# A change to a kernel

A Trainium2 kernel in raw Bass. Each change is traced through the code before it is run; then its result is given, and at the end why.

## The inputs

From the reference program:

~~~python
D_MODEL = 1024
BATCH = 1
SEQ = 512
DEPTH = 1
D_RWKV = D_MODEL
RWKV_HEAD = 64
RWKV_HEADS = D_RWKV // RWKV_HEAD
LORA_W = 64
LORA_A = 64
LORA_G = 128
DECAY_SCALE = math.exp(-0.5)
GN_EPS = 64e-5
D_CONV = D_MODEL
CONV_WIDTH = 31
N_EXPERTS = 64
TOP_K = 8
N_GROUPS = 8
TOPK_GROUPS = 4
D_EXPERT = 256
D_SHARED = 256
ROUTED_SCALE = 2.5
MOE_BLOCK = 1024
N_BRANCH = 2
LN_EPS = 1e-5
RW_SPLITS = (D_RWKV, D_RWKV, D_RWKV, LORA_W, LORA_W, LORA_A, LORA_A, LORA_G)
RW_COLS = sum(RW_SPLITS)
P_TOTAL = RW_COLS + 2 * D_CONV + N_BRANCH * D_MODEL
kernel_name = "hybrid_rwkv7_conformer_moe_encoder"
_drawn_inputs = setup_inputs
def setup_inputs(seed: int = 0) -> dict:
    key = jax.random.key(seed)
    ks = iter(jax.random.split(key, 48))
    L, D, E, F, Fs = DEPTH, D_MODEL, N_EXPERTS, D_EXPERT, D_SHARED
    beta = (8.0 * DEPTH) ** -0.25
    nrm = lambda shape, s: jax.random.normal(next(ks), shape, jnp.float32) * s
    uni = lambda shape, lo, hi: jax.random.uniform(next(ks), shape, jnp.float32, lo, hi)
    gain = lambda shape: 1.0 + nrm(shape, 0.05)
    return {
        "x": nrm((BATCH, SEQ, D), 1.0),
        "c": nrm((BATCH, D), 1.0),
        "ada_w": nrm((L, D, 6 * D), 0.5 * D ** -0.5),
        "ada_b": nrm((L, 6 * D), 0.02),
        "w_in": nrm((L, D, P_TOTAL), D ** -0.5),
        "shift_mu": uni((L, 2, RW_COLS), 0.0, 0.5),
        "w0": uni((L, 2, D_RWKV), -5.0, 1.0),
        "w_up": nrm((L, 2, LORA_W, D_RWKV), 0.1),
        "a0": nrm((L, 2, D_RWKV), 0.2),
        "a_up": nrm((L, 2, LORA_A, D_RWKV), 0.5 * LORA_A ** -0.5),
        "g_up": nrm((L, LORA_G, D_RWKV), LORA_G ** -0.5),
        "k_k": 0.85 + nrm((L, D_RWKV), 0.05),
        "k_a": gain((L, D_RWKV)),
        "r_k": nrm((L, RWKV_HEADS, RWKV_HEAD), 0.1),
        "lnx_w": gain((L, D_RWKV)),
        "lnx_b": nrm((L, D_RWKV), 0.02),
        "conv_w": nrm((L, CONV_WIDTH, D_CONV), CONV_WIDTH ** -0.5),
        "conv_b": nrm((L, D_CONV), 0.02),
        "cnorm_w": gain((L, D_CONV)),
        "cnorm_b": nrm((L, D_CONV), 0.02),
        "cpw_w": nrm((L, D_CONV, D), beta * D_CONV ** -0.5),
        "cpw_b": nrm((L, D), 0.02),
        "gate_b": nrm((L, N_BRANCH, D), 0.1),
        "w_o": nrm((L, D, D), beta * D ** -0.5),
        "ln1_w": gain((L, D)),
        "ln1_b": nrm((L, D), 0.02),
        "router_w": nrm((L, D, E), D ** -0.5),
        "router_b": nrm((L, E), 0.01),
        "exp_gate": nrm((L, E, D, F), D ** -0.5),
        "exp_up": nrm((L, E, D, F), D ** -0.5),
        "exp_down": nrm((L, E, F, D), beta * F ** -0.5),
        "sh_gate": nrm((L, D, Fs), D ** -0.5),
        "sh_up": nrm((L, D, Fs), D ** -0.5),
        "sh_down": nrm((L, Fs, D), beta * Fs ** -0.5),
        "ln2_w": gain((L, D)),
        "ln2_b": nrm((L, D), 0.02),
    }
def setup_inputs(seed=0):
    import zlib
    import numpy as np
    out = dict(_drawn_inputs(seed))
    spreads = {}
    factors = {'lnx_b': 2.804, 'conv_b': 2.867, 'cnorm_b': 3.016, 'ln2_b': 2.943, 'cnorm_w': 2.823}
    for name, (base, spread) in spreads.items():
        noise = np.random.default_rng([zlib.crc32(name.encode()), seed]).standard_normal(out[name].shape)
        drawn = base * np.exp(spread * noise) if base else spread * noise
        out[name] = __import__('jax').numpy.asarray(drawn.astype(out[name].dtype))
    for name, factor in factors.items():
        out[name] = (out[name] * factor).astype(out[name].dtype)
    return out
~~~

## The kernel

This version passes the check below. Parts that the changes do not touch are left out, as marked.

~~~python
from contextlib import ExitStack
import math
import concourse.bass as bass
from concourse import mybir
F32 = mybir.dt.float32
I32 = mybir.dt.int32
F32R = mybir.dt.float32r
ALU = mybir.AluOpType
ACT = mybir.ActivationFunctionType
AX_X = mybir.AxisListType.X
P = 128
T = 512
# ... lines 13 to 22 left out
def hold(pool, sem, value, held):
    pool.wait_ge(sem, value)
    pool.sem_inc(held, 1)
class Chain:
    def __init__(self, eng, sem, held=None):
        self.eng, self.sem, self.n, self.trip, self.held = eng, sem, 0, 0, held
# ... lines 29 to 33 left out
    def mark(self, ins):
        ins.then_inc(self.sem, 1)
        self.n += 1
    def wait(self, but=0):
        if self.held is None:
            self.eng.wait_ge(self.sem, self.trip + self.n - but)
        else:
            hold(self.eng, self.sem, self.trip + self.n, self.held)
# ... lines 42 to 44 left out
class Scope:
# ... lines 46 to 55 left out
    def sem(self, name):
        self.sems.append(self.nc.alloc_semaphore(f"{self.stage}_{name}"))
        return self.sems[-1]
HD = 64
C = 64
LEVELS = 6
MASKS = {"mlow": (LEVELS - 1, C // 2), "mup": (LEVELS - 1, C // 2), "mg": (2, 2, C), "side": (2,), "eye": (C,),
         "sum64": (P,), "mean64": (P,), "cmask": (T,)}
def scan_masks(nc, g, ch, mlow, mup, mg):
# ... lines 65 to 68 left out
    def same_block(ap, b, lo_half=0, half=None):
        size = 2 * b if half is None else b
# ... lines 71 to 94 left out
    half, below = C // 2, LEVELS - 1
    for name, wide in (("mlow", mlow), ("mup", mup)):
        narrow = g[name]
        ch(nc.gpsimd.tensor_tensor(narrow[:], wide[:, 0:below, 0:half], wide[:, 0:below, half:C], ALU.add))
        for at in (C, C + half):
            ch(nc.gpsimd.tensor_tensor(narrow[:], narrow[:], wide[:, 0:below, at:at + half], ALU.add))
    ch(nc.gpsimd.tensor_tensor(g["mg"][:].rearrange("p d n c -> p (d n) c"), mg[:].rearrange("p d n c -> p (d n) c")[:, :, 0:C],
                               mg[:].rearrange("p d n c -> p (d n) c")[:, :, C:P], ALU.add))
    ch(nc.gpsimd.tensor_tensor(g["side"][:, 0:1], mup[:, below, half:half + 1], mup[:, below, C + half:C + half + 1], ALU.add))
# ... lines 104 to 108 left out
def modulation_and_norm(nc, g, x, c, ada_w, ada_b, shift_mu, conv_w, conv_b, cnorm_w, cnorm_b, cpw_b, gate_b,
                        w0, a0, k_k, k_a, r_k, lnx_w, lnx_b, w_in):
    with ExitStack() as ctx:
# ... lines 112 to 134 left out
        part_done = s.sem("part_done")
        tp = [s.ps(f"tp{i}") for i in range(4)]
        x_in, c_in, w_high = s.sem("x_in"), s.sem("c_in"), s.sem("w_high")
        w_pre = [s.sem(f"w_pre{n}") for n in range(RAW)]
        mod_cols, tp_high, col_done = s.sem("mod_cols"), s.sem("tp_high"), s.sem("col_done")
        aw_in = [s.sem(f"aw_in{i}") for i in range(NG)]
        silu_done, mod_done, var_done, std_done, xn_done, tp_done, tp_used, dve, masks = (s.sem(n) for n in (
            "silu_done mod_done var_done std_done xn_done tp_done tp_used dve masks".split()))
        rows_in, rows_turned, rows_read = s.sem("rows_in"), s.sem("rows_turned"), s.sem("rows_read")
# ... lines 144 to 240 left out
        def _(v):
# ... lines 242 to 246 left out
            v.sem_inc(rows_read, 1)
# ... lines 248 to 257 left out
            v.sem_inc(rows_read, 1)
# ... lines 259 to 280 left out
            def u_of(h):
                cs = slice(4 * h, 4 * h + 4)
# ... lines 283 to 334 left out
def projections_and_conv(nc, g, ada_w, ada_b, w_in, cpw_w, w_up, a_up):
    with ExitStack() as ctx:
# ... lines 337 to 364 left out
        w_at = [s.sem(f"w_at{i}") for i in range(RAW)]
        aw_at = [s.sem(f"aw_at{i}") for i in range(2)]
        stored = [s.sem(f"stored{i}") for i in range(N_ST)]
        taken = [s.sem(f"taken{i}") for i in range(BANKS_P)]
# ... lines 369 to 371 left out
        S = {n: s.sem(n) for n in names}
# ... lines 373 to 436 left out
        def _(pool):
# ... lines 438 to 440 left out
            def decay_and_rate(d):
                pool.wait_ge(S["th"], 2 * d + 2)
                ch(nc.gpsimd.tensor_scalar(tw[d], tw[d], -DS / 2, -DS / 2, ALU.mult, ALU.add))
                pool.sem_inc(S["logw"], 1)
# ... lines 445 to 467 left out
        def _(pe):
# ... lines 469 to 511 left out
            def low_rank(d):
# ... lines 513 to 519 left out
                for h in range(2):
                    ts = slice(h * T // 2, (h + 1) * T // 2)
# ... lines 522 to 643 left out
        def _(v):
# ... lines 645 to 651 left out
            def evict(n):
# ... lines 653 to 658 left out
                elif kind in RKV or kind == "lora":
                    tile = slice(TILE0[kind] + i, TILE0[kind] + i + 1)
# ... lines 661 to 669 left out
            def taps(count):
                for _ in range(count):
# ... lines 672 to 696 left out
            def scan(d):
                v.wait_ge(S["logw"], d + 1)
                r = slice(None) if d == 0 else slice(None, None, -1)
# ... lines 700 to 742 left out
def constants(nc, g):
    with ExitStack() as ctx:
        s = Scope(nc, ctx, "const")
        ms, done = s.sem("ms"), s.sem("done")
# ... lines 747 to 769 left out
HEADS = [slice(h * HD, (h + 1) * HD) for h in range(2)]
# ... lines 771 to 786 left out
class BankPlan:
    def __init__(self):
        self.place, self.behind, self.keys = {}, {}, []
        self.holder, self.age, self.count, self.clock = [None] * N_BANKS, [0] * N_BANKS, [0] * N_BANKS, 0
# ... lines 791 to 794 left out
    def take(self, key):
# ... lines 796 to 798 left out
        self.place[key] = (b, n, self.count[b])
        self.behind[key] = [k for k in dict.fromkeys(self.holder[b:b + n]) if k is not None]
        self.keys.append(key)
        self.count[b] += 1
        for i in range(b, b + n):
            self.holder[i], self.age[i] = key, self.clock
def rwkv(nc, g, w_up, a_up, g_up):
    plan = BankPlan()
    with ExitStack() as ctx:
# ... lines 808 to 841 left out
        full = [s.sem(f"full{i}") for i in range(N_BANKS)]
        free = [s.sem(f"free{i}") for i in range(N_BANKS)]
# ... lines 844 to 846 left out
        S = {n: s.sem(n) for n in names}
        in_ready, wst_ready = ([s.sem(f"{n}{i}") for i in range(2)] for n in ("in_ready", "wst_ready"))
        fin_ready = [s.sem(f"fin_ready{i}") for i in range(3)]
# ... lines 850 to 861 left out
        def after(eng, sem, count):
            if count > 0:
                eng.wait_ge(sem, count)
# ... lines 865 to 878 left out
        def _(sp):
            sp.sem_inc(in_ready[0], 48)
            sp.sem_inc(wst_ready[0], 64)
            def load_inputs(p):
                after(sp, S["bon_done"], p - 1)
# ... lines 884 to 896 left out
            def load_fin(p):
                after(sp, S["merged"], p - 2)
# ... lines 899 to 924 left out
        def _(pool):
# ... lines 926 to 935 left out
            def rates(q):
# ... lines 937 to 945 left out
                pool.sem_inc(S["rated"], 1)
# ... lines 947 to 961 left out
            def norms(p):
# ... lines 963 to 967 left out
                pool.sem_inc(S["normed"], 1)
# ... lines 969 to 1010 left out
            def level_masks():
# ... lines 1012 to 1025 left out
                pool.sem_inc(S["masks"], 1)
            for done in ("logw", "rated", "edone", "kb_ready", "qr_ready"):
                pool.sem_inc(S[done], 2)
            for done in ("rkk", "normed"):
                pool.sem_inc(S[done], 1)
# ... lines 1031 to 1052 left out
        def _(pe):
# ... lines 1054 to 1065 left out
            def column(m):
                return slice(MID + m * C, MID + (m + 1) * C)
            tflat = tbank[:].rearrange("p b t -> p (b t)")
            def low_rank(q):
# ... lines 1070 to 1074 left out
                for h in range(2):
                    ts = slice(h * T // 2, (h + 1) * T // 2)
# ... lines 1077 to 1114 left out
            def turn(name, J):
# ... lines 1116 to 1123 left out
                for i in range(QUAD):
                    ns = slice(2 * i, 2 * i + 2)
# ... lines 1126 to 1139 left out
            def load_start(J):
# ... lines 1141 to 1144 left out
                after(pe, S["tt_ready"], STEPS * J)
# ... lines 1146 to 1194 left out
            def value_sums(J, at):
# ... lines 1196 to 1198 left out
                if at == 0:
# ... lines 1200 to 1202 left out
                    after(pe, S["y_full"], J)
                    if d == 0:
                        after(pe, S["y_read"], J // 2)
# ... lines 1206 to 1208 left out
                for i in range(QUAD):
                    for h in range(2):
                        n, c = QUAD * h + i, 2 * i + of_y
                        cs, ks = slice(c * C, (c + 1) * C), HEADS[of_y]
                        ins = add(ybank[HEADS[h], cs], Vtm[ks, n], MKs[d][ks, n, 1], d == 0 and at == 0 and i == 0)
                    for h in range(2):
# ... lines 1215 to 1217 left out
                        cs, ks = slice(c * C, (c + 1) * C), HEADS[of_s]
# ... lines 1219 to 1221 left out
            def applied_sums(J, at):
# ... lines 1223 to 1230 left out
                for i in range(QUAD):
                    for h in range(2):
                        n, m, c = QUAD * h + i, slot(h, i), 2 * i + of_y
                        cs, ks = slice(c * C, (c + 1) * C), HEADS[of_y]
                        ins = add(ybank[HEADS[h], cs], AC[ks, m, 1], RBs[d][ks, n, 0], False)
                    for h in range(2):
# ... lines 1237 to 1239 left out
                        cs, ks = slice(c * C, (c + 1) * C), HEADS[of_s]
                        ins = add(sbank[HEADS[h], cs], RBs[d][ks, n, 1], AC[ks, m, 1], False)
                ins.then_inc(S["ys_done" if at == 0 else "s_full"], 1)
            def state(J, n):
# ... lines 1244 to 1246 left out
                cs = slice(c * C, (c + 1) * C)
                if n == 1:
                    wait_read(pe, "PR", J)
                    pe.sem_inc(S["ys_done"], 1)
# ... lines 1251 to 1330 left out
        def _(act):
# ... lines 1332 to 1340 left out
            def tanh_parts(q):
# ... lines 1342 to 1350 left out
                act.sem_inc(S["th"], 1)
# ... lines 1352 to 1402 left out
            def deviation_root(p):
                if pair(p):
                    after(act, S["scaled"], p)
# ... lines 1406 to 1436 left out
            def copy_k(J):
                if job(J):
                    o = wait_full(act, "TK", J)
                    after(act, S["ys_done"], 4 * J - 2)
                    now_read(nc.scalar.activation(Kt[:].rearrange("p (h i) t -> p h i t", h=2), by_head(o), ACT.Copy), "TK", J)
            def copy_v(J):
                if job(J):
                    o = wait_full(act, "TV", J)
                    after(act, S["ys_done"], 4 * J - 2)
# ... lines 1446 to 1448 left out
            def copy_bonus(p):
                if pair(p):
                    after(act, S["merged"], p - 2)
                    now_read(nc.scalar.activation(bon[p % 3][:], wait_full(act, "BO", 2 * p), ACT.Copy), "BO", 2 * p)
            def copy_gate(p):
                if pair(p):
                    after(act, S["merged"], p - 2)
                    now_read(nc.scalar.activation(gbuf[p % 3][:], wait_full(act, "G", 2 * p), ACT.Copy), "G", 2 * p)
            for done in ("th", "exps"):
                act.sem_inc(S[done], 2)
            for done in ("kk_done", "kk_sq"):
                act.sem_inc(S[done], 1)
# ... lines 1461 to 1510 left out
        def _(v):
            ch = Chain(v, S["vchain"])
            v.sem_inc(S["kk_rn"], 4)
            v.sem_inc(S["scanned"], 2)
# ... lines 1515 to 1518 left out
            def norm_inverse(p, quarter):
                if pair(p, 1):
                    ch.wait()
                    cs = slice(quarter * P, (quarter + 1) * P)
                    nc.vector.reciprocal(nrm[:, cs], nrm[:, cs]).then_inc(S["kk_rn"], 1)
            def inverse_deviation(p, quarter):
                if pair(p):
                    wait_read(v, "VAR", 2 * p)
                    cs = slice(quarter * P, (quarter + 1) * P)
                    ch.mark(nc.vector.reciprocal(rstd[:, cs], rstd[:, cs]))
            def scan(q):
                if job(q, 2):
                    v.wait_ge(S["logw"], q + 1)
                    v.wait_ge(S["exps"], q)
                    r = slice(None) if q % 2 == 0 else slice(None, None, -1)
# ... lines 1534 to 1537 left out
            def start_of(q):
                if job(q):
                    o = wait_full(v, "GB", q)[:, :, 0:MID].rearrange("p h (b t) -> p h b t", b=2)
                    to = T0s[q % 2][:].rearrange("p (b h i) t -> p h b (i t)", b=2, h=2)
                    after(v, S["t_full"], STEPS * (q - 2) + 1)
# ... lines 1543 to 1549 left out
            def b_keys(q):
                if job(q):
                    o = wait_full(v, "GB", q)[:, :, MID:].rearrange("p h (i t) -> p h i t", i=QUAD)
                    after(v, S["s_full"], 7 * (q - 2) + 1)
# ... lines 1554 to 1565 left out
            def mask(J, j):
                if job(J):
                    o = wait_full(v, f"O{j}", J)
                    if j == 1:
                        after(v, S["t_full"], STEPS * J)
# ... lines 1571 to 1580 left out
            def read_states(J):
# ... lines 1582 to 1585 left out
                after(v, S["y_full"], J)
# ... lines 1587 to 1596 left out
            def centre(p):
                if pair(p):
# ... lines 1599 to 1601 left out
                    v.sem_inc(S["cent"], 1)
            def merge(p, part):
# ... lines 1604 to 1606 left out
                if part == 0:
                    after(v, S["merged"], p)
# ... lines 1609 to 1676 left out
MAX_BLOCKS = (T * TOP_K - E) // P + E
SLOTS = 2
TRIPS = (MAX_BLOCKS - 1) // 2
# ... lines 1680 to 1682 left out
NO_ROW = 65536
# ... lines 1684 to 1688 left out
def mix_and_route(nc, g, x, w_o, ln1_w, ln1_b, router_w, router_b, sh_gate, sh_up, sh_down):
    with ExitStack() as ctx:
# ... lines 1691 to 1716 left out
        before = s.sb("before", [P, P])
# ... lines 1718 to 1729 left out
        (u2_normed, scaled, x_in, rows_in, sh_in, mixed, mix_read, var1, std1, u2_ready, tp_done, tp_read, u2_out, cols_set,
         rt_in, h_done, gate_read, up_read, shd_in, sh_silu, logit, score, sel_done, dve, consts, a_ready,
         pos_done, pos_read, cnt_done, nb_ready, ci_done, m_ready, eb_done, x1_out, pc, acc_sem, row1) = (s.sem(n) for n in (
# ... lines 1733 to 1735 left out
        wo_in = [s.sem(f"wo_in{k}") for k in range(KC)]
# ... lines 1737 to 1757 left out
        def _(pool):
# ... lines 1759 to 1772 left out
            for n, step in ((0, 1), (GCOLS, TOP_K)):
# ... lines 1774 to 1777 left out
                nc.gpsimd.memset(cols[:, :, n + 2], -float(NO_ROW)).then_inc(cols_set, 1)
            pool.wait_ge(cols_set, 7)
            nc.gpsimd.tensor_copy(g["place"][:], place[:]).then_inc(consts, 1)
            for q in range(SLOTS):
# ... lines 1782 to 1788 left out
        def _(pe):
# ... lines 1790 to 1823 left out
            pe.wait_ge(consts, 4 + SLOTS)
# ... lines 1825 to 1853 left out
        def _(v):
# ... lines 1855 to 1867 left out
            for t in range(TT):
                v.wait_ge(mixed, t + 1)
                for h in range(2):
                    hs_ = slice(h * 512, (h + 1) * 512)
# ... lines 1872 to 1883 left out
                nc.vector.tensor_copy(u2T[:, 4 * h:4 * h + 4, t * P:(t + 1) * P],
                                      bank[n % 2][:].rearrange("p (k t) -> p k t", k=4)).then_inc(tp_read, 1)
            v.wait_ge(rt_in, 32)
            v.wait_ge(consts, 4 + SLOTS)
            for t in range(TT):
                v.wait_ge(score, t + 1)
                ch(nc.vector.tensor_tensor(sel[:, t], sc[:, t], rb[:], ALU.add))
                for q in range(GROUPS):
                    ch.mark(nc.vector.max(m8[:, t, q], sel[:, t, q * PER_GROUP:(q + 1) * PER_GROUP]))
                ch.wait()
                ch(nc.vector.tensor_tensor(gsx[:, t, 4:12], m8[:, t, :, 0], m8[:, t, :, 1], ALU.add))
                ch(nc.vector.max(t8[:, t], gsx[:, t]))
                ch(nc.vector.match_replace(gr[:, t], t8[:, t], gsx[:, t], -BIG))
                ch(nc.vector.tensor_scalar(gr[:, t], gr[:, t], -BIG / 2, -BIG, ALU.is_gt, ALU.mult))
                gv = gr[:, t, 4:12].unsqueeze(2).broadcast_to([P, GROUPS, PER_GROUP])
                ch(nc.vector.tensor_tensor(sel[:, t].rearrange("p (q n) -> p q n", q=GROUPS),
                                           sel[:, t].rearrange("p (q n) -> p q n", q=GROUPS), gv, ALU.add))
                ch(nc.vector.max(t8[:, t], sel[:, t]))
                ch(nc.vector.match_replace(er[:, t], t8[:, t], sel[:, t], -3e38))
                ch(nc.vector.tensor_scalar(A[:, t], er[:, t], -2e38, None, ALU.is_lt))
                v.sem_inc(a_ready, 1)
                ch(nc.vector.tensor_tensor(wgt[:, t], sc[:, t], A[:, t], ALU.mult))
                ch(nc.vector.tensor_reduce(ws[:, t:t + 1], wgt[:, t], AX_X, ALU.add))
                ch(nc.vector.reciprocal(ws[:, t:t + 1], ws[:, t:t + 1]))
                ch.mark(nc.vector.tensor_scalar(wgt[:, t], wgt[:, t], ws[:, t:t + 1], ROUTED_SCALE, ALU.mult, ALU.mult))
                ch.mark(nc.vector.tensor_tensor_scan(rk[:, t], ones[:, 0:E], A[:, t], 0.0, ALU.mult, ALU.add))
            def shared_product(f):
                v.wait_ge(h_done, 2 * f + 2)
                v.wait_ge(sh_silu, f + 1)
                nc.vector.tensor_tensor(hT[:, f], hs[:, f], bank[5 + 2 * f][:], ALU.mult).then_inc(up_read, 1)
            v.wait_ge(mixed, TT)
            shared_product(0)
            v.wait_ge(cnt_done, 1)
            for j in range(3):
                ch.mark(nc.vector.tensor_scalar(cnt[:, j:j + 1], bank[2][0:E, 0:1], float(P * (j + 1)), None, ALU.is_gt))
            ch.wait()
            ch(nc.vector.tensor_reduce(nb[:], cnt[:], AX_X, ALU.add))
            v.sem_inc(nb_ready, 1)
            for t in range(TT):
                v.wait_ge(pos_done, TT)
                nc.vector.scalar_tensor_tensor(g["pos"][:, :, t], bank[3][:, t * E:(t + 1) * E], 1.0, A[:, t],
                                               ALU.add, ALU.mult).then_inc(pos_read, 1)
            def own(c):
                return g["own"][:, :, :, c].rearrange("p e t -> p t e")
            ch.mark(nc.vector.tensor_tensor(own(0), rk[:], A[:], ALU.subtract))
            ch(nc.vector.tensor_copy(own(1), wgt[:]))
            ch(nc.vector.tensor_tensor(rest[:], wgt[:], own(1), ALU.subtract))
            ch(nc.vector.tensor_copy(own(2), rest[:]))
            ch.mark(nc.vector.tensor_tensor(own(3), rest[:], own(2), ALU.subtract))
            ch.mark(nc.vector.memset(g["c0"][:, 0:E], 0.0))
            ch(nc.vector.tensor_copy(g["table"][0:1, 0:E], iob[0:1]))
            v.wait_ge(ci_done, 1)
            ch(nc.vector.tensor_copy(ci[:], bank[0][0:E, 0:1]))
            ch.mark(nc.vector.tensor_scalar(M[:], iob[:, 0:OVER], ci[:], None, ALU.is_ge))
            ch(nc.vector.tensor_scalar(nbr[:], ones[0:E], nb[:], None, ALU.mult))
            v.sem_inc(m_ready, 1)
            shared_product(1)
            v.wait_ge(eb_done, 1)
            ch.mark(nc.vector.tensor_scalar(g["table"][0:1, E:NBT], bank[1][0:1, 0:OVER], float(E - 1), None, ALU.min))
            ch.mark(nc.vector.tensor_scalar(g["table"][0:1, NBT:NBT + 1], bank[1][0:1, P:P + 1], float(E - 1), None, ALU.add))
            ch(nc.vector.tensor_tensor(g["c0"][:, E:NBT], place[:, 0:OVER], bank[1][:, E:E + OVER], ALU.subtract))
            ch(nc.vector.tensor_scalar(g["c0"][:, E:NBT], g["c0"][:, E:NBT], float(P), None, ALU.mult))
def moe(nc, g, exp_gate, exp_up, exp_down, ln2_w, ln2_b):
    with ExitStack() as ctx:
        s = Scope(nc, ctx, "moe")
        raw = [s.sb(f"raw{p}", [P, 2, KC, F_EXP]) for p in range(SLOTS)]
        w_hi = [s.sb(f"w_hi{p}", [P, KC, 2, F_EXP], F32R) for p in range(SLOTS)]
        w_lo = [s.sb(f"w_lo{p}", [P, KC, 2, F_EXP], F32R) for p in range(SLOTS)]
        wd = [s.sb(f"wd{p}", [P, 2, D]) for p in range(SLOTS)]
        xg = [s.sb(f"xg{p}", [P, D]) for p in range(SLOTS)]
        x_hi, x_lo = (s.sb(n, [P, KC, P], F32R) for n in ("x_hi", "x_lo"))
        S_ = s.sb("S", [P, TT, P], BF16)
        pos = s.sb("pos", [P, TT])
        hs, hm = s.sb("hs", [P, F_EXP]), s.sb("hm", [P, F_EXP])
        hT = s.sb("hT", [P, 2, P])
        y = [s.sb(f"y{p}", [P, D]) for p in range(SLOTS)]
        val = s.sb("val", [P, NBT, GRP])
        idx = [s.sb(f"idx{p}", [P, 1], I32) for p in range(SLOTS)]
        sidx = [s.sb(f"sidx{p}", [P, 1], I32) for p in range(SLOTS)]
        pH = s.ps("pH")
# ... lines 1964 to 1971 stand in the diff
             "h_turned h_read d_done y0_read y1_read dch held rows_in").split())
        block = ctx.enter_context(nc.Block())
        def count(eng):
            return eng.value_load(g["table"][0:1, NBT:NBT + 1], min_val=E - 1, max_val=MAX_BLOCKS - 1)
        def expert(eng, b):
            return bass.ds(eng.value_load(g["table"][0:1, bass.ds(b, 1)], min_val=0, max_val=E - 1), 1)
        def blocks(eng, first, body, last):
            m = count(eng)
            first()
            with eng.Fori(0, TRIPS) as i:
                with eng.If(2 * i + 1 < m):
                    body(2 * i + 1, 1, i)
                    body(2 * i + 2, 0, i + 1)
            half = m // 2
            last(2 * half + 1, half)
            return half + 1
        @block.sync
        def _(sp):
            def load_up(b, p, e):
                sp.dma_start(raw[p][:, 0], exp_gate[0, e].rearrange("a (p k) f -> p (a k) f", p=P)).then_inc(g_in[p], 16)
                sp.dma_start(raw[p][:, 1], exp_up[0, e].rearrange("a (p k) f -> p (a k) f", p=P)).then_inc(u_in[p], 16)
            def load_down(b, p, e):
# ... lines 1994 to 2015 stand in the diff
            def gather(b, q):
                hold(pool, i_ready, b + 1, held)
                pool.indirect_dma_start(out=xg[q][:], out_offset=None, in_=g["u2d"][:],
                                        in_offset=bass.IndirectOffsetOnAxis(ap=idx[q][:, 0:1], axis=0),
                                        bounds_check=T - 1, oob_is_err=False).then_inc(gathered[q], 16)
# ... lines 2021 to 2036 stand in the diff
                hold(pool, x_turned, 4, held)
                gather(3, 1)
            def body(b, p, i):
                hold(pool, x_turned, 2 * b + 4, held)
                gather(b + 3, 1 - p)
                scatter(b - 1, 1 - p, i + (p - 1))
            def last(b, i):
# ... lines 2044 to 2049 stand in the diff
            pool.wait_ge(u_in[0], 16 * (half + 1))
        @block.tensor
        def _(pe):
            hm3 = hm[:].rearrange("t (p c) -> t c p", c=2)
            def indices(b, q):
                pe.wait_ge(s_built, b + 1)
                for t in range(TT):
                    ins = nc.tensor.matmul(pI[:, 0:GRP * GCOLS], S_[:, t], g["rhs"][:, q, t], start=(t == 0), stop=(t == TT - 1))
                ins.then_inc(i_done, 1)
            def turn_x(b, q, n):
                pe.wait_ge(gathered[q], 16 * (n + 1))
                x3 = xg[q][:].rearrange("t (p k) -> t k p", k=KC)
                for h in range(2):
                    for k in range(4):
                        ins = nc.tensor.transpose(pX[h][:, k * P:(k + 1) * P], x3[:, 4 * h + k], g["ident"][:])
                    ins.then_inc(x_turned, 1)
            def hidden(b, p):
                pe.wait_ge(x_split, 2 * b + 2)
                pe.wait_ge(hm_done, b + 1)
                for k in range(KC):
                    if k % 2 == 0:
                        pe.wait_ge(w_split, 4 * b + k // 2 + 1)
                    for n, (a, w) in enumerate(((x_hi, w_hi), (x_hi, w_lo), (x_lo, w_hi))):
                        ins = nc.tensor.matmul(pH[:], a[:, k], w[p][:, k].rearrange("p w f -> p (w f)"),
                                               start=(k == 0 and n == 0), stop=(k == KC - 1 and n == 2))
                ins.then_inc(h_done, 1)
            def down(b, q, n):
                pe.wait_ge(h_read, b + 1)
                pe.wait_ge(d_in[q], 16 * (n + 1))
                for h, used in ((0, y0_read), (1, y1_read)):
                    pe.wait_ge(used, b + 1)
                    for f in range(2):
                        ins = nc.tensor.matmul(pY[h][:], hT[:, f], wd[q][:, f, h * 512:(h + 1) * 512], start=(f == 0), stop=(f == 1))
                    ins.then_inc(d_done, 1)
            def turn_hidden(b):
                pe.wait_ge(hm_done, b + 2)
# ... lines 2086 to 2093 stand in the diff
                indices(b, b % 2)
            turn_x(0, 0, 0)
            def first():
                hidden(0, 0)
                pe.wait_ge(i_ready, 3)
                indices(3, 1)
                turn_x(1, 1, 0)
                turn_hidden(0)
            def body(b, p, i):
                hidden(b, p)
                pe.wait_ge(i_ready, b + 3)
                indices(b + 3, 1 - p)
                turn_x(b + 1, 1 - p, i + p)
                down(b - 1, 1 - p, i + (p - 1))
                turn_hidden(b)
            def last(b, i):
                hidden(b, 1)
                down(b - 1, 0, i)
                turn_hidden(b)
                down(b, 1, i)
            blocks(pe, first, body, last)
        @block.scalar
        def _(act):
            def high(b, p, n):
                act.wait_ge(g_in[p], 16 * (n + 1))
                act.wait_ge(u_in[p], 16 * (n + 1))
                for c in range(4):
                    ks = slice(2 * c, 2 * c + 2)
                    nc.scalar.activation(w_hi[p][:, ks].rearrange("p k w f -> p w k f"), raw[p][:, :, ks], ACT.Copy) \
                       .then_inc(w_high, 1)
            def read_x(b):
                for h in range(2):
                    act.wait_ge(x_turned, 2 * b + h + 1)
                    nc.scalar.activation(x_hi[:, 4 * h:4 * h + 4], pX[h][:].rearrange("p (k t) -> p k t", k=4), ACT.Copy) \
                       .then_inc(x_high, 1)
            def silu(b):
                act.wait_ge(h_done, b + 1)
                nc.scalar.activation(hs[:], pH[:, 0:F_EXP], ACT.Silu).then_inc(silu_done, 1)
            def read_hidden(b):
# ... lines 2133 to 2141 stand in the diff
            def first():
                high(1, 1, 0)
                silu(0)
                read_x(1)
                read_hidden(0)
            def body(b, p, i):
                high(b + 1, 1 - p, i + p)
                silu(b)
                read_x(b + 1)
                read_y(b - 1, 1 - p, i + (p - 1))
                read_hidden(b)
            def last(b, i):
                silu(b)
                read_y(b - 1, 0, i)
                read_hidden(b)
                read_y(b, 1, i)
            blocks(act, first, body, last)
        @block.vector
        def _(v):
            ch = Chain(v, dch)
            def match(b, q):
                e = expert(v, b)
                ch.mark(nc.vector.tensor_copy(g["rhs"][:, q, :, FIRST_OWN:FIRST_OWN + OWN], g["own"][:, e].rearrange("p a t c -> p (a t) c")))
                ch(nc.vector.tensor_scalar(pos[:], g["pos"][:, e].rearrange("p a t -> p (a t)"),
                                           g["c0"][:, bass.ds(b, 1)], None, ALU.subtract))
                for t in range(TT):
                    ins = nc.vector.tensor_scalar(S_[:, t], g["place"][:], pos[:, t:t + 1], None, ALU.is_equal)
                    if t < TT - 1:
                        ch.mark(ins)
                ch.wait()
                ins.then_inc(s_built, 1)
            def rows(b, q):
                v.wait_ge(i_done, b + 1)
                ch(nc.vector.tensor_reduce(val[:, bass.ds(b, 1)].rearrange("p a c -> p (a c)"), pI[:, 0:GRP * GCOLS].rearrange("p (a c) -> p a c", a=GRP), AX_X, ALU.add))
                nc.vector.tensor_scalar(idx[q][:], val[:, bass.ds(b, 1), 0], float(NO_ROW), None, ALU.add).then_inc(i_ready, 1)
            def low(b, p):
                for c in range(4):
                    ks = slice(2 * c, 2 * c + 2)
                    v.wait_ge(w_high, 4 * b + c + 1)
                    nc.vector.tensor_tensor(w_lo[p][:, ks].rearrange("p k w f -> p w k f"), raw[p][:, :, ks],
                                            w_hi[p][:, ks].rearrange("p k w f -> p w k f").bitcast(F32), ALU.subtract) \
                      .then_inc(w_split, 1)
            def x_low(b):
                for h in range(2):
                    v.wait_ge(x_high, 2 * b + h + 1)
                    nc.vector.tensor_tensor(x_lo[:, 4 * h:4 * h + 4], pX[h][:].rearrange("p (k t) -> p k t", k=4),
                                            x_hi[:, 4 * h:4 * h + 4].bitcast(F32), ALU.subtract).then_inc(x_split, 1)
            def product(b):
# ... lines 2190 to 2197 stand in the diff
                match(b, b)
                rows(b, b)
            match(2, 0)
            low(0, 0)
            x_low(0)
            rows(2, 0)
            def first():
                match(3, 1)
                low(1, 1)
                product(0)
                x_low(1)
                rows(3, 1)
            def body(b, p, i):
                ch.enter(b - 1, 7)
                match(b + 3, 1 - p)
                low(b + 1, 1 - p)
                product(b)
                x_low(b + 1)
                rows(b + 3, 1 - p)
                read_y(b - 1, 1 - p, i + (p - 1))
                assert ch.n - ch.start == ch.length, ch.n - ch.start
                ch.n = ch.start
            def last(b, i):
                ch.enter(b - 1, 7)
                product(b)
                read_y(b - 1, 0, i)
                read_y(b, 1, i)
                v.wait_ge(y1_read, b + 2)
            blocks(v, first, body, last)
            v.wait_ge(rows_in, 48)
            nc.vector.tensor_scalar(g["last_rows"][:, 0], g["last_rows"][:, 0], 1.0, None, ALU.add)
def last_norm(nc, g, out):
    with ExitStack() as ctx:
        s = Scope(nc, ctx, "last")
        rows = g["last_rows"]
        yb = s.sb("yb", [P, TT, TOP_K, D])
        acc = s.sb("acc", [P, TT, D])
        st = s.sb("st", [P, TT, 2, 6])
        mv = s.sb("mv", [P, TT, 2])
        rstd, shift = s.sb("rstd", [P, TT]), s.sb("shift", [P, TT])
        bank = [s.ps(f"bank{i}") for i in range(8)]
        (normed, scaled, last_ready, var_done, std_done, ready, out_ready, stored, dve, summed, paired) = (s.sem(n) for n in (
            "normed scaled last_ready var_done std_done ready out_ready stored dve summed paired").split())
        yb_in = [s.sem(f"yb_in{n}") for n in range(2 * TT)]
        block = ctx.enter_context(nc.Block())
        @block.sync
        def _(sp):
            y3 = g["ybuf"].rearrange("(t k) d -> t k d", k=TOP_K)
            for t in range(TT):
                sp.dma_start(yb[:, t, ON_PE:], y3[t * P:(t + 1) * P, ON_PE:]).then_inc(yb_in[2 * t + 1], 16)
                sp.dma_start(yb[:, t, 0:ON_PE], y3[t * P:(t + 1) * P, 0:ON_PE]).then_inc(yb_in[2 * t], 16)
            for t in range(TT):
                if t < TT - 1:
                    sp.wait_ge(out_ready, t + 1)
                else:
                    sp.wait_ge(last_ready, 1)
                sp.dma_start(out[0, t * P:(t + 1) * P], acc[:, t]).then_inc(stored, 16)
            sp.wait_ge(stored, 16 * TT)
        @block.tensor
        def _(pe):
            for t in range(TT):
                for h in range(2):
                    for f in range(2):
                        nc.tensor.matmul(bank[2 * t + h][:], g["u1T"][:, f, t * P:(t + 1) * P],
                                         g["shd"][:, f, h * 512:(h + 1) * 512], start=(f == 0), stop=False)
            for t in range(TT):
                pe.wait_ge(yb_in[2 * t], 16)
                for h in range(2):
                    for k in range(ON_PE):
                        ins = nc.tensor.matmul(bank[2 * t + h][:], g["ident"][:], yb[:, t, k, h * 512:(h + 1) * 512],
                                               start=False, stop=(k == ON_PE - 1))
                    ins.then_inc(summed, 1)
        @block.scalar
        def _(act):
            for t in range(TT):
                act.wait_ge(var_done, t + 1)
                nc.scalar.activation(rstd[:, t:t + 1], mv[:, t, 1:2], ACT.Sqrt, bias=g["eps"][:, 0:1]).then_inc(std_done, 1)
                act.wait_ge(ready, t + 1)
                nc.scalar.activation(acc[:, t], acc[:, t], ACT.Identity, scale=rstd[:, t:t + 1], bias=shift[:, t:t + 1]) \
                  .then_inc(normed, 1)
        @block.vector
        def _(v):
            ch = Chain(v, dve)
            for t in range(TT):
# ... lines 2282 to 2287 left out
                for h in range(2):
                    v.wait_ge(summed, 2 * t + h + 1)
                    hs = slice(h * 512, (h + 1) * 512)
# ... lines 2291 to 2322 left out
def hybrid_encoder_layer(nc, a, out):
    with ExitStack() as ctx:
# ... lines 2325 to 2370 left out
        g["rhs"] = sb("rhs", [P, SLOTS, TT, GRP * GCOLS], BF16)
# ... lines 2372 to 2392 left out
~~~

## The check

Each version is built for the chip and then run in the instruction-level simulator with its race detector on. The run must end, and the outputs must be finite and agree with the reference within bounds. A version can fail by a data race, a semaphore race, a deadlock, NaN or inf, wrong values, a read of memory that it has not written, or a refusal by the build. The simulator fills memory that was never written with NaN and refuses most reads of bytes that still belong to an earlier tile. The race detector takes semaphore waits and drains, with what follows from them, as order. Queue order serves between TensorE's matmuls and transposes, except in the row-tile case below; on another engine it does not order a compute instruction's write after an earlier compute instruction's read, whatever the distance. It also counts as data races, when nothing orders them, two engines on one PSUM bank and 32-partition quadrant, reads included; two matmuls from different row tiles of one tiling mode into one bank and quadrant; and two Pool instructions in which different Q7 cores both read or both write the same 16 partitions, the cores being counted from each operand's start partition. A wait on an engine's compute instruction covers its earlier compute instructions. Most reads of SBUF or PSUM bytes last written under another tensor's name are refused, padding included.

## Change 1, to the kernel above

~~~diff
--- before.py
+++ after.py
@@ -1964,8 +1964,8 @@
         pX = [s.ps(f"pX{h}") for h in range(2)]
         pY = [s.ps(f"pY{h}") for h in range(2)]
         pT, pI = s.ps("pT"), s.ps("pI")
-        g_in, u_in, d_in, gathered, scattered, y_free = ([s.sem(f"{n}{p}") for p in range(SLOTS)] for n in (
-            "g_in", "u_in", "d_in", "gathered", "scattered", "y_free"))
+        g_in, u_in, d_in, gathered, scattered = ([s.sem(f"{n}{p}") for p in range(SLOTS)] for n in (
+            "g_in", "u_in", "d_in", "gathered", "scattered"))
         (s_built, i_done, i_ready, x_zero, x_turned, x_high, x_split, w_high, w_split, h_done, silu_done, hm_done,
          h_turned, h_read, d_done, y0_read, y1_read, dch, held, rows_in) = (s.sem(n) for n in (
              "s_built i_done i_ready x_zero x_turned x_high x_split w_high w_split h_done silu_done hm_done "
@@ -1994,22 +1994,24 @@
                 sp.dma_start(wd[p][:], exp_down[0, e].rearrange("a (p c) d -> p (a c) d", p=P)).then_inc(d_in[p], 16)
             for b in range(2):
                 load_up(b, b, slice(b, b + 1))
-                load_down(b, b, slice(b, b + 1))
+            m = count(sp)
+            def body(b, p):
+                ahead, now = expert(sp, b + 2), expert(sp, b)
+                sp.wait_ge(w_split, 4 * b + 4)
+                load_up(b + 2, p, ahead)
+                sp.wait_ge(d_done, 2 * b + 2)
+                load_down(b, p, now)
+            with sp.Fori(0, TRIPS) as i:
+                with sp.If(2 * i + 1 < m):
+                    body(2 * i, 0)
+                    body(2 * i + 1, 1)
+            half = m // 2
+            for p in range(2):
+                b = 2 * half + p
+                sp.wait_ge(d_done, 2 * b + 2)
+                load_down(b, p, expert(sp, b))
             for n, vec in enumerate((g["mod"][0][5 * D:6 * D], ln2_w[0], ln2_b[0])):
                 sp.dma_start(g["last_rows"][:, n], row_of(vec)).then_inc(rows_in, 16)
-            m = count(sp)
-            sp.wait_ge(w_split, 4)
-            load_up(2, 0, slice(2, 3))
-            def body(b, p, after):
-                e, following = expert(sp, b), expert(sp, b + 1)
-                sp.wait_ge(w_split, 4 * b)
-                load_up(b + 1, 1 - p, following)
-                sp.wait_ge(d_done, 2 * after)
-                load_down(b, p, e)
-            with sp.Fori(0, TRIPS) as i:
-                with sp.If(2 * i + 1 < m):
-                    body(2 * i + 2, 0, 2 * i + 1)
-                    body(2 * i + 3, 1, 2 * i + 2)
             sp.wait_ge(rows_in, 48)
         @block.gpsimd
         def _(pool):
@@ -2021,16 +2023,22 @@
             def scatter(b, q, n):
                 hold(pool, y0_read, b + 2, held)
                 hold(pool, y1_read, b + 2, held)
+                put(q)
+            def put(q):
                 pool.indirect_dma_start(out=g["ybuf"][:], out_offset=bass.IndirectOffsetOnAxis(ap=sidx[q][:, 0:1], axis=0),
                                         in_=y[q][:], in_offset=None, bounds_check=T * TOP_K - 1, oob_is_err=False) \
                     .then_inc(scattered[q], 16)
-                hold(pool, scattered[q], 16 * (n + 1), held)
-                pool.sem_inc(y_free[q], 1)
             for q in range(SLOTS):
                 nc.gpsimd.memset(xg[q][:], 0.0).then_inc(x_zero, 1)
             pool.wait_ge(x_zero, SLOTS)
             for q in range(SLOTS):
                 gather(q, q)
+            for q in range(SLOTS):
+                nc.gpsimd.memset(sidx[q][:], NO_ROW).then_inc(x_zero, 1)
+                nc.gpsimd.memset(y[q][:], 0.0).then_inc(x_zero, 1)
+            pool.wait_ge(x_zero, 3 * SLOTS)
+            for q in range(SLOTS):
+                put(q)
             hold(pool, x_turned, 2, held)
             gather(2, 0)
             def first():
@@ -2044,6 +2052,8 @@
                 scatter(b - 1, 0, i)
                 scatter(b, 1, i)
             half = blocks(pool, first, body, last)
+            for q in range(SLOTS):
+                hold(pool, scattered[q], 16 * half + 16, held)
             pool.wait_ge(gathered[0], 16 * (half + 1))
             pool.wait_ge(gathered[1], 16 * (half + 1))
             pool.wait_ge(g_in[0], 16 * (half + 1))
@@ -2086,8 +2096,9 @@
                 for f in range(2):
                     ins = nc.tensor.transpose(pT[:, f * P:(f + 1) * P], hm3[:, f], g["ident"][:])
                 ins.then_inc(h_turned, 1)
-            for sem in (hm_done, y0_read, y1_read, *y_free):
+            for sem in (hm_done, y0_read, y1_read):
                 pe.sem_inc(sem, 1)
+            pe.sem_inc(d_done, 4)
             for b in range(3):
                 if b > 0:
                     pe.wait_ge(i_ready, b)
@@ -2133,9 +2144,9 @@
                 act.wait_ge(h_turned, b + 1)
                 nc.scalar.activation(hT[:], pT[:, 0:2 * P].rearrange("p (f t) -> p f t", f=2), ACT.Copy).then_inc(h_read, 1)
             def read_y(b, q, n):
-                act.wait_ge(d_done, 2 * b + 1)
+                act.wait_ge(d_done, 2 * b + 5)
                 act.wait_ge(i_ready, b + 1)
-                act.wait_ge(y_free[q], n + 1)
+                act.wait_ge(scattered[q], 16 * n + 16)
                 nc.scalar.activation(y[q][:, 0:512], pY[0][:], ACT.Copy, scale=val[:, bass.ds(b, 1), 2]).then_inc(y0_read, 1)
             high(0, 0, 0)
             read_x(0)
@@ -2190,8 +2201,8 @@
                 v.wait_ge(silu_done, b + 1)
                 nc.vector.tensor_tensor(hm[:], hs[:], pH[:, F_EXP:2 * F_EXP], ALU.mult).then_inc(hm_done, 1)
             def read_y(b, q, n):
-                v.wait_ge(y_free[q], n + 1)
-                v.wait_ge(d_done, 2 * b + 2)
+                v.wait_ge(scattered[q], 16 * n + 16)
+                v.wait_ge(d_done, 2 * b + 6)
                 ch.mark(nc.vector.tensor_scalar(sidx[q][:], val[:, bass.ds(b, 1), 1], float(NO_ROW), None, ALU.add))
                 nc.vector.tensor_scalar(y[q][:, 512:D], pY[1][:], val[:, bass.ds(b, 1), 2], None, ALU.mult).then_inc(y1_read, 1)
             for b in range(2):
~~~

### Trace

1. The diff, hunk by hunk.
   - Hunk 1 drops the semaphore pair `y_free`. `g_in`, `u_in`, `d_in`, `gathered` and `scattered` stay.
   - Hunk 2 rewrites the SP stream. Only `load_up` of blocks 0 and 1 comes first, then a loop of `body(b, p)` that loads up-weights two ahead and down-weights of the present block, then two trailing `load_down` calls. The `last_rows` loads move behind them. It touches `raw`, `wd`, `g_in`, `u_in`, `d_in`, and waits on `w_split` and `d_done`.
   - Hunk 3 (Pool) splits `scatter` into waits plus `put(q)`, drops the wait on `scattered` and the `y_free` increment, and adds memsets of `sidx[q]` and `y[q]` with two initial `put` calls.
   - Hunk 4 (Pool tail) adds waits on `scattered[q]` at `16 * half + 16`.
   - Hunk 5 (PE) drops the `y_free` increments and adds `pe.sem_inc(d_done, 4)`.
   - Hunks 6 and 7 (ACT, DVE `read_y`) raise the `d_done` thresholds by 4 and replace `y_free` by `scattered[q]` at `16 * n + 16`.

2. Trip counts. With H = m // 2, the SP loop runs for every i with `2 * i + 1 < m`. For m = 63 that is i = 0..30, which is 31 trips = H. For m = 64, i = 0..31, 32 trips = H. MAX_BLOCKS is 4032 // 128 + 64 = 95, so TRIPS = 47; m = 94 gives i up to 46, 47 trips. The loop holds exactly H trips in every case, and the other engines end with `last(2 * half + 1, half)`, so blocks 0 to 2H+1 are processed.

3. `d_done` offset. PE adds 4 first, then 2 per `down`. After `down(0)` to `down(k)` the value is 4 + 2(k+1). ACT waits 2b+5, the first half of `down(b)`: for b = 0, 5. DVE waits 2b+6: for b = 0, 6, the second half. SP waits 2b+2 before `load_down(b)`: b = 0 needs 2 and b = 1 needs 4, both met by the initial 4; b = 2 needs 6, so `down(0)` has finished reading `wd[0]`. For b = 10, 22 = 4 + 18, `down(8)` finished. The slot is free each time. Does `down(b)` find its weights? It waits `d_in[q]` at 16(n+1) with n = b // 2, and `load_down(b)` is load number b // 2 + 1 of its slot. The loop covers 0..2H-1 and the tail covers 2H and 2H+1. Closed.

4. `raw` reuse. `load_up(b + 2, p, ahead)` follows `sp.wait_ge(w_split, 4 * b + 4)`, that is all four parts of `low(b)`. Each `low` part waits on `w_high`, so ACT's reads of `raw[p]` are also before it. No overwrite of a live slot. Could SP stall the pipeline in a circle? In SP `body(2)`, `w_split` 12 needs `low(2)`, whose raw data was loaded in `body(0)`; before that SP's `d_done` waits are for `down(-1)`-like values already supplied by the 4. In general, `load_up(b + 2)` comes after a wait for `down(b-3)`, while `high(b + 2)` belongs to trip b+1. No circle in the steady state.

5. `scattered` protocol. The two initial `put` calls bring each `scattered[q]` to 16. `read_y(0, 0, 0)` waits 16, `read_y(2, 0, 1)` waits 32, which needs the put of block 0. The next put on a slot is issued only after `y0_read` and `y1_read` at b+2, and both readers pass their `scattered` wait before incrementing those. So neither `y` nor `sidx` is overwritten under a DMA, and no later increment can meet an earlier wait. The memsets raise `x_zero` by 4 to 6 = `3 * SLOTS` before the puts. `sidx` holds 65536, above the bound 4095, with `oob_is_err=False`, so no row is addressed in `ybuf`. Closed.

6. Pool tail, `scattered`. What is `half` there? `half = blocks(pool, first, body, last)`, and `blocks` ends with `return half + 1`. So Pool's `half` is H+1, not H. The new wait is 16(H+1) + 16 = 16(H+2). Each slot has one initial put, and scatters of H+1 blocks (slot 0: 0, 2, ..., 2H; slot 1: 1, ..., 2H+1). The total is 16(H+2). It matches and confirms the meaning of `half`.

7. Pool tail, `gathered`. `pool.wait_ge(gathered[0], 16 * (half + 1))` is 16(H+2). Slot 0 gathers: 0, 2, then b+3 for b = 2i+1 in the body, i.e. 4 up to 2H+2, which is H+2. Slot 1: 1, 3, then up to 2H+3, also H+2. It matches.

8. Pool tail, `g_in` and `u_in`. The unchanged lines are `pool.wait_ge(g_in[0], 16 * (half + 1))` and `pool.wait_ge(u_in[0], 16 * (half + 1))`, both 16(H+2). Before the change slot 0 received `load_up` of 0, of 2 ahead of the loop, and of 2i+4 in each trip: blocks 0, 2, ..., 2H+2, which is H+2 loads. After the change slot 0 receives `load_up(0, ...)` and `load_up(b + 2, 0, ...)` with b = 2i, i = 0..H-1: blocks 0, 2, ..., 2H, which is H+1 loads. So `g_in[0]` ends at 16(H+1), 16 below the wait. For m = 63: 32 loads give 512, while the wait asks for 528.

9. Can another increment fill the gap? `g_in` and `u_in` are incremented only in `load_up`, called only from the SP block: twice before the loop and once per `body`. The tail loop `for p in range(2)` calls only `load_down`. The semaphores are per-slot, so slot 1 loads do not help. The count is short by 16 for any m, even m with H at its maximum of 47. Pool therefore never leaves the wait on `g_in[0]`.

10. Remaining places. ACT's `high` goes up to block 2H+1 with n = H, waiting 16(H+1), which is met, so the compute streams finish. `rows_in` is raised by SP after its tail loads, and DVE waits 48 at its end; SP's tail needs `down(2H-1)`, at 4H+4, which does not depend on `rows_in`. No other hang and no earlier race shows in the printed lines.

11. Forecast. The buffer, PSUM and semaphore protocols introduced by the change hold. The speculative extra load of block 2H+2 is gone, but the Pool's closing waits still count it. That wait is unsatisfiable on every schedule, so the kernel hangs at the end of the MoE stage.

Verdict before the run: it deadlocks (chance of passing: 3 in 100).

### Result

The version deadlocked.

~~~text
DeadlockException: Deadlock detected!
simulate(): machine quiescent with 5 timeline(s) still parked — deadlock:
  The program has branches, so an instruction said to be still to come may never run.
  Core 0: PL is stuck at I-14905 (EventSemaphore): moe_g_in0 (Sem100) is 544 and must be >= 560. Everything found on this core that adds to it has run; SP I-14639 (DMACopy, kernel.py:1991) is the last in program order.
  Core 0: DVE is stuck at I-15908 (EventSemaphore, just after kernel.py:2239): barrier_Pool_Activation_PE_DVE_SP_release (Sem97) is 0 and must be >= 1. PL I-15913 (EventSemaphore, just before kernel.py:50) would add 4, but comes 4 instructions after I-14905, where PL is stuck; 3 more instructions would add to it.
  Core 0: ACT is stuck at I-15904 (EventSemaphore, just after kernel.py:2150): barrier_Pool_Activation_PE_DVE_SP_release (Sem97) is 0 and must be >= 1. PL I-15913 (EventSemaphore, just before kernel.py:50) would add 4, but comes 4 instructions after I-14905, where PL is stuck; 3 more instructions would add to it.
  Core 0: SP is stuck at I-15910 (EventSemaphore, just after kernel.py:2014): barrier_Pool_Activation_PE_DVE_SP_release (Sem97) is 0 and must be >= 1. PL I-15913 (EventSemaphore, just before kernel.py:50) would add 4, but comes 4 instructions after I-14905, where PL is stuck; 3 more instructions would add to it.
  ... the rest is left out
~~~

## Trying a fix

Steps 8 and 9 found this fault. PL is parked on `moe_g_in0` at 544, needing 560: 34 loads of slot 0 against 35 waited for, so Pool's `half` is 34. The repair makes both closing counts, `g_in[0]` and the same slip in `u_in[0]`, equal `16 * half`.

~~~diff
--- before.py
+++ after.py
@@ -2057,6 +2057,6 @@
             pool.wait_ge(gathered[0], 16 * (half + 1))
             pool.wait_ge(gathered[1], 16 * (half + 1))
-            pool.wait_ge(g_in[0], 16 * (half + 1))
-            pool.wait_ge(u_in[0], 16 * (half + 1))
+            pool.wait_ge(g_in[0], 16 * half)
+            pool.wait_ge(u_in[0], 16 * half)
         @block.tensor
         def _(pe):
~~~

Slot 0 gets one load before the SP loop and one per trip, so both semaphores end at 16 times Pool's `half`, 544 in this run. Pool then reaches the barrier where the other engines stand. No memory or count is added. The remaining risk is a fault that the hang hid; the messages show none, so passing is likely. Chance of passing: 86 in 100.

The patched version passed the check.

The run shows that both closing waits are now met and shows no second fault, the unserialised puts into `ybuf` included; the patched version was not run on a chip. The patch cures the fault and gives up nothing of the change. Deleting both waits would be another mend, untested: `high` already waits for each slot 0 load in `g_in[0]` and `u_in[0]`. The `u_in[0]` line was not tested alone.

## Why change 1 failed

The rule that decides is that a wait for a count needs at least that many increments; it rests on the code's arithmetic and the message. What protected the closing waits before the change was the surplus prefetch of block 2H+2 into slot 0, which no `high` reads. The hang page of the Trainium skill lists unsatisfiable semaphore waits as a cause of hangs, so a chip would hang too; not run.

The trace in hindsight. Step 8 decided it, by counting the loads of slot 0 before and after the change. Step 6 made it possible by reading Pool's `half` as H + 1, and step 9 ruled out other increments. The run had H = 33 where the trace's example had H = 31; the gap of 16 is the same. The printed messages put DVE, ACT and SP at the closing barrier, which agrees with step 10; the line for PE is left out. The patched version keeps the new `d_done` offset and `scattered` protocol, which settles for the simulator the doubts closed in steps 3 to 7.

To carry over. When a change drops a surplus prefetch or reshapes a load loop, recount the increments of each semaphore that the changed code raises against every wait on it, including closing waits on another engine that the diff leaves alone, and check what a returned loop count really holds.
